# A change to a kernel

A Trainium2 kernel in raw Bass. Each change is traced through the code before it is run; then its result is given, and at the end why.

## The inputs

From the reference program:

~~~python
D_MODEL = 1024
BATCH = 1
SEQ = 512
DEPTH = 2
DEC_BATCH = 8
DEC_SEQ = 4
PAST_LEN = 4096
PAGE_SIZE = 128
N_MIXERS = 2
N_POOL_LAYERS = (DEPTH + N_MIXERS - 1) // N_MIXERS
N_LRU_LAYERS = DEPTH // N_MIXERS
POOL_GROUPS = 4
POOL_WINDOWS = (2, 4, 8, 16)
POOL_GW = D_MODEL // POOL_GROUPS
POOL_BUF = max(POOL_WINDOWS) - 1
LRU_WIDTH = D_MODEL
LRU_BLOCKS = 4
LRU_BW = LRU_WIDTH // LRU_BLOCKS
CONV_WIDTH = 4
LRU_C = 8.0
N_EXPERTS = 16
N_EXPERT_GROUPS = 4
EXPERTS_PER_GROUP = N_EXPERTS // N_EXPERT_GROUPS
TOP_K = 2
D_FF = 512
EPS = 1e-6
kernel_name = "hybrid_pool_rglru_shared_router_moe_adaln_step"
~~~

The reference program's inputs, by name, type and shape:

~~~text
x_prompt: float32 [1, 512, 1024]
x_sample: float32 [8, 4, 1024]
c_prompt: float32 [1, 1024]
c_sample: float32 [8, 1024]
state_pool_buf: float32 [1, 8, 15, 1024]
state_conv_buf: float32 [1, 8, 3, 1024]
state_lru_h: float32 [1, 8, 1024]
w_mod: float32 [2, 1024, 6144]
b_mod: float32 [2, 6144]
norm_g: float32 [2, 2, 1024]
pool_w: float32 [1, 4, 256, 256]
pool_scale: float32 [1, 1024]
lru_w_x: float32 [1, 1024, 1024]
lru_b_x: float32 [1, 1024]
lru_w_y: float32 [1, 1024, 1024]
lru_b_y: float32 [1, 1024]
conv_w: float32 [1, 4, 1024]
conv_b: float32 [1, 1024]
lru_w_a: float32 [1, 4, 256, 256]
lru_b_a: float32 [1, 1024]
lru_w_i: float32 [1, 4, 256, 256]
lru_b_i: float32 [1, 1024]
lru_lambda: float32 [1, 1024]
lru_w_out: float32 [1, 1024, 1024]
lru_b_out: float32 [1, 1024]
router_w: float32 [1024, 16]
router_b: float32 [16]
moe_w_gate: float32 [2, 16, 1024, 512]
moe_w_up: float32 [2, 16, 1024, 512]
moe_w_down: float32 [2, 16, 512, 1024]
final_g: float32 [1024]
~~~

## The kernel

This version passes the check below. Parts that the changes do not touch are left out, as marked.

~~~python
from contextlib import ExitStack
import concourse.bass as bass
from concourse import mybir
P = 128
ALU = mybir.AluOpType
ACT = mybir.ActivationFunctionType
F32 = mybir.dt.float32
BF16 = mybir.dt.bfloat16
I32 = mybir.dt.int32
AX = mybir.AxisListType.X
POOL_WINDOWS = (2, 4, 8, 16)
LRU_C = 8.0
EPS = 1e-6
BIG = 1e30
GELU = ACT.Gelu_apprx_tanh
def hybrid_trunk_kernel(nc, x_prompt, x_sample, c_prompt, c_sample, state_pool_buf, state_conv_buf, state_lru_h,
                        w_mod, b_mod, norm_g, pool_w, pool_scale, lru_w_x, lru_b_x, lru_w_y, lru_b_y,
                        conv_w, conv_b, lru_w_a, lru_b_a, lru_w_i, lru_b_i, lru_lambda, lru_w_out, lru_b_out,
# ... lines 19 to 21 left out
    _, S, D = x_prompt.shape
    NB, SS, _ = x_sample.shape
    NS = NB * SS
    T = S + NS
    DC = D // P
    NQ = 1 + NB
# ... lines 28 to 31 left out
    CH = CW - 1
    NE, F = moe_w_gate.shape[1], moe_w_gate.shape[3]
    FC = F // P
    NG = 4
    EG = NE // NG
    HALF = 512
    H2 = T // 2
    HP = S - H2
    NT = (T + P - 1) // P
    TW = [min(P, T - j * P) for j in range(NT)]
    NPT = S // P
    PLACES = 32
    GROUP_CAPS = [4] * 3 + [3] * 6 + [2] * 7
    GROUP_OF = [p for p, n in enumerate(GROUP_CAPS) for _ in range(n)]
    NTILE = len(GROUP_OF) // 4
    TILE_POS = [GROUP_OF[4 * t:4 * t + 4] for t in range(NTILE)]
    LAST_TILE = [max(t for t in range(NTILE) if p in TILE_POS[t]) for p in range(NE)]
    NOV = 10
    NL = NTILE + NOV
    RING = 6
    assert len(GROUP_CAPS) == NE and len(GROUP_OF) == 4 * NTILE
    UNIT = DC * HALF
    assert UNIT == FC * D and D == 2 * HALF and S == HALF and F == HALF
    CT = 4
    QW = P // CT
    BATCH = CT * HALF
    NBATCH = w_mod.shape[2] // BATCH
    PIECE = UNIT // 2
# ... lines 60 to 65 stand in the diff
    NOWHERE = 4000
    OF_PARITY = [(NTILE + 1 - b) // 2 for b in range(2)]
    STEPS = [(0, 0, 0), (0, 1, 0)]
    for t in range(NTILE):
        STEPS += [(1, h, t) for h in range(2)] + [(0, h, t + 1) for h in range(2) if t + 1 < NTILE] + [
            (2, h, t) for h in range(2)]
    FIRST_USE, LAST_USE = {}, {}
    for n, (part, h, t) in enumerate(STEPS):
        for p in TILE_POS[t]:
            FIRST_USE.setdefault((p, part, h), n)
            LAST_USE[p, part, h] = n
    LOADS = sorted(FIRST_USE, key=lambda u: (FIRST_USE[u], u))
    HELD = [[] for _ in range(XRING)]
    slots = [(n - XRING, x) for n, x in enumerate([MRING, MRING + 1, *range(MRING), *range(MRING + 2, XRING)])]
    for u in LOADS:
        slots.sort()
        x = slots.pop(0)[1]
        HELD[x].append(u)
        slots.append((LAST_USE[u], x))
    SLOT = {u: x for x in range(XRING) for u in HELD[x]}
    with ExitStack() as ctx:
        def sb(name, shape, dt=F32):
            return ctx.enter_context(nc.sbuf_tensor(name, shape, dt))
        def sem(name):
            return ctx.enter_context(nc.semaphore(name))
        WORK = 18688
        ring = [sb(f"ring{i}", [P, UNIT]) for i in range(RING)]
        xT = sb("xT", [P, DC, T])
        hT = sb("hT", [P, DC, T])
        work = sb("work", [P, WORK])
# ... lines 96 to 101 left out
        VEC = ["norm_g0", "norm_g1", "norm_g2", "norm_g3", "pool_scale", "final_g", "b_x", "b_y",
# ... lines 103 to 119 left out
        rstd = work[:, WORK - T:WORK]
# ... lines 121 to 140 left out
        bank = [ctx.enter_context(nc.psum_tensor(f"bank{i}", [P, HALF], F32)) for i in range(8)]
        def vec(name, c=None):
            n = VEC.index(name) if name in VEC else {"lam": len(VEC), "b_out": len(VEC) + 1}[name]
            return vecT[:, n * DC:(n + 1) * DC] if c is None else vecT[:, n * DC + c:n * DC + c + 1]
        piece = ([r[:, h * PIECE:(h + 1) * PIECE] for r in ring for h in range(2)]
                 + [hT[:, :, :].rearrange("p c t -> p (c t)")[:, h * PIECE:(h + 1) * PIECE] for h in range(2)]
                 + [work[:, 10496 + h * PIECE:10496 + (h + 1) * PIECE] for h in range(4)])
        assert len(piece) == XRING and 10496 + 4 * PIECE == WORK
        def area(at, n):
            return work[:, at:at + n], at + n
        xtok, at = area(0, NPT * D)
        xtok = xtok.rearrange("p (j d) -> p j d", j=NPT)
        xtok_s, at = area(at, D)
        rows, at = area(at, 5 * P)
        rows = rows.rearrange("p (n d) -> p n d", n=5)
        st_rows, at = area(at, 3 * D)
        st_rows = st_rows.rearrange("p (n d) -> p n d", n=3)
        craw, at = area(at, NQ * DC)
        pooledT, at = area(0, DC * T)
        pooledT = pooledT.rearrange("p (c t) -> p c t", c=DC)
        pw, at = area(at, 2 * NG * 256)
        pw = pw.rearrange("p (g k n) -> p g k n", g=NG, k=2)
        psum_a, at = area(at, 2 * S)
        psum_b, at = area(at, 2 * S)
        psum_a, psum_b = [x.rearrange("p (c t) -> p c t", c=2) for x in (psum_a, psum_b)]
        sbuf_n = 2 * NB * (PB + SS)
        spool_a, at = area(at, sbuf_n)
        spool_b, at = area(at, sbuf_n)
        spool_a, spool_b = [x.rearrange("p (c b t) -> p c b t", c=2, b=NB) for x in (spool_a, spool_b)]
        tail_rows, at = area(at, 2 * D)
        tail_rows = tail_rows.rearrange("p (n d) -> p n d", n=2)
        assert at <= 13312
        at = 0
        xg, xe, sg, hid, hidT, ys = [], [], [], [], [], []
        for b in range(2):
            for lst, n in ((xg, D), (xe, D), (sg, F), (hid, F), (hidT, F), (ys, D)):
                v, at = area(at, n)
                lst.append(v)
        xe = [x.rearrange("p (c t) -> p c t", c=DC) for x in xe]
        hidT = [x.rearrange("p (c t) -> p c t", c=FC) for x in hidT]
        route, at = area(at, 24 * NT * NE)
# ... lines 182 to 193 left out
        lt_f, lt_g = (flat[:, (15 + n) * NT * NE:(15 + n) * NT * NE + NL] for n in range(2))
        reached = flat[:, 18 * NT * NE:18 * NT * NE + 2 * NT * (NL + 1)].rearrange("p (i t) -> p i t", i=2 * NT)
        ov_le = flat[:, 22 * NT * NE:22 * NT * NE + NOV * NE].rearrange("p (t e) -> p t e", t=NOV)
        place_row, at = area(at, P)
        place_1h = work[:, 2 * D:2 * D + 2 * NT * P].rearrange("p (i s) -> p i s", i=2 * NT)
        rowof = work[:, 5 * D + 3 * F:5 * D + 3 * F + 2 * NT * NL].rearrange("p (i t) -> p i t", i=2 * NT)
        logitT = work[0:NE, D:D + T]
        assert 2 * NT * P <= 3 * F and 2 * NT * NL <= 3 * F
        htok = [ys[0], ys[1]]
        yl = [[work[:, (2 * j + k) * D:(2 * j + k + 1) * D] for k in range(2)] for j in range(NT)]
        ysum_c = [work[:, (2 * NT + b) * D:(2 * NT + b + 1) * D] for b in range(2)]
        x_row = [work[:, D:2 * D], work[:, 4 * D + 3 * F:5 * D + 3 * F]]
        gate_row = work[0:NS + 1, 5 * D + 4 * F:6 * D + 4 * F]
        x_last = [ring[3][:, j * D:(j + 1) * D] for j in range(NPT)] + [ring[4][:, 0:D]]
        gate_last = [ring[4][:, D:2 * D]] * NPT + [ring[4][:, 2 * D:3 * D]]
        final_row = ring[4][:, 3 * D:4 * D]
        assert at <= WORK
        at = 0
        e2, at = area(at, DC * T)
        xb = e2[:, 0:DC * (CH + S)].rearrange("p (c t) -> p c t", c=DC)
        e2 = e2.rearrange("p (c t) -> p c t", c=DC)
        xcT, at = area(at, DC * T)
        ybT, at = area(at, DC * T)
        xcT, ybT = [x.rearrange("p (c t) -> p c t", c=DC) for x in (xcT, ybT)]
        xbs, at = area(at, DC * NB * (CH + SS))
# ... lines 219 to 234 stand in the diff
        gate_rows = nc.dram_tensor("gate_rows", [NS + 1, D], F32).ap()
        piece_loaded = [sem(f"piece_loaded{i}") for i in range(XRING)]
        gate_sem = sem("stage_gate")
        vec_step = sem("vec_step")
        act_step = sem("act_step")
        pool_step = sem("pool_step")
        in_loaded = sem("in_loaded")
        state_loaded = sem("state_loaded")
        router_loaded = sem("router_loaded")
        small_loaded = sem("small_loaded")
        blocks_loaded = sem("blocks_loaded")
        poolw_loaded = sem("poolw_loaded")
        stored = sem("stored")
        copied = sem("copied")
        turned = sem("turned")
        turned_out = sem("turned_out")
        mod_used = sem("mod_used")
        mod_done = sem("mod_done")
        silu_c = sem("silu_c")
        mrow_copied = sem("mrow_copied")
        mod_evicted = sem("mod_evicted")
        sq_ready = sem("sq_ready")
        sq_summed = sem("sq_summed")
        mean_ready = sem("mean_ready")
        normed = sem("normed")
        chunk_ready = sem("chunk_ready")
        pooled_ready = sem("pooled_ready")
        mixed = sem("mixed")
        mixed_added = sem("mixed_added")
        tail_turned = sem("tail_turned")
# ... lines 265 to 270 stand in the diff
        gates_read = sem("gates_read")
        mult_done = sem("mult_done")
        waits_seen = sem("waits_seen")
        std_ready = sem("std_ready")
        power_ready = sem("power_ready")
        root_ready = sem("root_ready")
        lam_exp = sem("lam_exp")
        z_ready = sem("z_ready")
        o_done = sem("o_done")
        o_out = sem("o_out")
        o_added = sem("o_added")
        tails_ready = sem("tails_ready")
        gate_cols_ready = sem("gate_cols_ready")
        gate_row_stored = sem("gate_row_stored")
        x_rows_stored = [sem(f"x_rows_stored{b}") for b in range(2)]
        last_loaded = sem("last_loaded")
        last_gated = sem("last_gated")
        last_x = sem("last_x")
        last_squares = sem("last_squares")
        last_std = sem("last_std")
        y_ready = sem("y_ready")
        y_loaded = [sem(f"y_loaded{j}") for j in range(NT)]
        y_stored = sem("y_stored")
        ROUTE = ["turn", "turn_out", "rows_stored0", "rows_stored1", "list_ready", "y_scaled", "y_summed", "y_turned",
                 "y_added"]
        TILE = ["toks_ready", "yrows_ready", "gathered0", "gathered1", "tx_done", "xe_copied", "g_done", "u_done", "silu_done",
# ... lines 297 to 303 left out
        def loads_ahead(l, x):
            if l == 0:
                return DEPTH * NSL // MRING if x < MRING else 0
            return loads_ahead(0, x) + len(HELD[x]) + (1 if x < MRING and x % 2 == 0 else 0)
        block = ctx.enter_context(nc.Block())
        passed = {"pe": 0, "act": 0, "dve": 0, "pool": 0}
        def stage_end(eng, name):
            passed[name] += 1
            eng.drain().then_inc(gate_sem, 1)
# ... lines 313 to 335 left out
        def _(sp):
            def load_mod(l, parts):
                for i in parts:
                    u = l * NSL + i
                    b, k = i // SPB, i % SPB
                    if u >= MRING:
                        sp.wait_ge(mod_used, u - MRING + 1)
                    sp.dma_start(piece[u % MRING], w_mod[l][k * P:(k + 1) * P, b * BATCH:(b + 1) * BATCH]
                                 ).then_inc(piece_loaded[u % MRING], 16)
            def wait_used(l, u):
                p, part, h = u
                n = l * NTILE + LAST_TILE[p]
                if part < 2:
                    sp.wait_ge(ts[("g_done", "u_done")[part]], 2 * n + h + 1)
                else:
                    sp.wait_ge(ts["y_done"], 3 * n + 2 * h + 1)
            def load_piece(l, e, i, dst, loaded):
# ... lines 353 to 355 left out
                sp.dma_start(dst.rearrange("p (k n) -> p k n", k=kn), src[:, i % 2 * kn:(i % 2 + 1) * kn, :]
                             ).then_inc(loaded, 16)
            def load_moe(l):
                sp.wait_ge(rt[l]["order_ready"], l + 1)
                expert = {}
                for u in LOADS:
# ... lines 362 to 364 left out
                    if p not in expert:
                        expert[p] = sp.value_load(order[0:1, p:p + 1], min_val=0, max_val=NE - 1)
                    if n > 0:
                        wait_used(l, HELD[x][n - 1])
                    elif x < MRING:
                        if l == 0:
                            sp.wait_ge(mod_used, DEPTH * NSL - MRING + x + 1)
                        else:
                            sp.wait_ge(lru_used, x // 2 + 1)
                    elif x < MRING + 2:
                        sp.wait_ge(rt[l]["turn"], 2 * NT)
                    else:
                        sp.wait_ge(rt[l]["list_ready"], 2)
                        if l == 0:
                            sp.wait_ge(mod_done, DEPTH * NBATCH)
                    load_piece(l, expert[p], 2 * part + h, piece[x], piece_loaded[x])
            def wait_last_use(l, x):
                wait_used(l, HELD[x][-1])
            def load_overflow(l):
                sp.wait_ge(rt[l]["list_ready"], 2)
                n_ov = sp.value_load(ovinfo[0:1, NOV:NOV + 1], min_val=0, max_val=NOV)
                with sp.If(n_ov > 0):
                    sp.wait_ge(ts["y_done"], 3 * NTILE * (l + 1))
                    with sp.Fori(0, n_ov) as i:
                        e = sp.value_load(ovinfo[0:1, bass.ds(i, 1)], min_val=0, max_val=NE - 1)
                        for h in range(6):
                            load_piece(l, e, h, piece[h], ov[l]["loaded"])
                        sp.wait_ge(ov[l]["y_done"], (i + 1) * 3)
                        sp.sem_inc(waits_seen, 1)
            def load_lru(l):
                for j in range(NT):
                    sp.wait_ge(y_loaded[j], 32)
                s = 0
                for w in (lru_w_x, lru_w_y, lru_w_out):
                    for half in range(2):
                        wait_last_use(l, 2 * s)
                        wait_last_use(l, 2 * s + 1)
                        sp.dma_start(ring[s][:, :].rearrange("p (k n) -> p k n", k=DC),
                                     w[0].rearrange("(k p) n -> p k n", p=P)[:, :, half * HALF:(half + 1) * HALF]
                                     ).then_inc(piece_loaded[2 * s], 16)
                        s += 1
            load_small(sp, SMALL[1::2])
            sp.wait_ge(small_loaded, 16 * N_SMALL)
            load_mod(0, range(0, 2))
            sp.dma_start(xtok, x_prompt[0].rearrange("(j p) d -> p j d", p=P)).then_inc(in_loaded, 16)
            load_mod(0, range(2, NSL))
            sp.dma_start(new_pool_sample[0][:, 0:PB - SS, :], state_pool_buf[0][:, SS:PB, :]).then_inc(copied, 16)
            load_mod(1, range(NSL))
# ... lines 413 to 418 stand in the diff
                sp.wait_ge(x_rows_stored[b], 16 * ((NT + 1 - b) // 2))
            sp.wait_ge(gate_row_stored, 16)
            for x in (6, 7):
                wait_last_use(1, x)
            sp.dma_start(ring[3][:, :].rearrange("p (j d) -> p j d", j=NPT),
                         x_rows[0:S, :].rearrange("(j p) d -> p j d", p=P)).then_inc(last_loaded, 16)
            for x in (8, 9):
                wait_last_use(1, x)
            sp.dma_start(x_last[NPT][0:NS, :], x_rows[S:T, :]).then_inc(last_loaded, 16)
            sp.dma_start(gate_last[0], gate_rows[0].partition_broadcast(P)).then_inc(last_loaded, 16)
            sp.dma_start(gate_last[NPT][0:NS, :], gate_rows[1:NS + 1, :]).then_inc(last_loaded, 16)
            sp.dma_start(final_row, final_g.partition_broadcast(P)).then_inc(last_loaded, 16)
            for j in range(NT):
                w = TW[j]
                sp.wait_ge(y_ready, j + 1)
                dst = y_prompt[0, j * P:(j + 1) * P, :] if w == P else y_sample.rearrange("b s d -> (b s) d")
                sp.dma_start(dst, yl[j][0][0:w, :]).then_inc(y_stored, 16)
            sp.wait_ge(y_stored, 16 * NT)
            sp.wait_ge(copied, 16)
        @block.tensor
        def _(pe):
            def turn_rows(groups, n):
                for parts in groups:
                    if n >= 4:
                        pe.wait_ge(turned_out, n - 3)
# ... lines 444 to 449 left out
            def mod(n, parts=range(SPB)):
                bk = bank[5 + n % 2]
                for i in parts:
                    u = n * SPB + i
                    pe.wait_ge(piece_loaded[u % MRING], 16 * (u // MRING + 1))
# ... lines 455 to 480 left out
            def mean(n):
                pe.wait_ge(sq_summed, n + 1)
                for h in range(2):
                    pe.matmul(bank[h][:, 0:H2], mean_w[:, :], hT[:, 0, h * H2:(h + 1) * H2]).then_inc(mean_ready, 1)
# ... lines 485 to 490 left out
            def pool_mix():
                tail(3, lambda c: hT[:, c, S - PB:S])
                tail(0, lambda c: hT[:, c, S:T])
# ... lines 494 to 496 left out
                for g in range(NG):
                    pe.wait_ge(pooled_ready, g + 1)
                    for m in range(2):
# ... lines 500 to 505 left out
                        for k in range(2):
                            last = pe.matmul(bank[2][:, i * NS:(i + 1) * NS], pw[:, g, k, m * P:(m + 1) * P],
                                             pooledT[:, 2 * g + k, S:T], start=(k == 0), stop=(k == 1))
# ... lines 509 to 523 left out
            def wait_weights(l, t, part, h):
                for p in sorted(set(TILE_POS[t])):
                    x = SLOT[p, part, h]
                    pe.wait_ge(piece_loaded[x], 16 * (loads_ahead(l, x) + HELD[x].index((p, part, h)) + 1))
# ... lines 528 to 580 left out
            def logits(l, h):
                pe.wait_ge(router_loaded, 32)
                for c in range(DC):
                    if h == 0:
                        pe.wait_ge(chunk_ready, l * DC + c + 1)
                    last = pe.matmul(bank[2 + h][0:NE, 0:H2], rw[:, c, :], hT[:, c, h * H2:(h + 1) * H2],
# ... lines 587 to 589 left out
            def moe(l):
                r, q = rt[l], ts
                logits(l, 1)
                for j in range(NT):
                    w = TW[j]
                    for half in range(2):
# ... lines 596 to 598 left out
                        for c in range(4):
                            last = pe.transpose(bank[half][0:w, c * P:(c + 1) * P],
                                                hT[:, 4 * half + c, j * P:j * P + w], ident[:, :])
# ... lines 602 to 671 left out
                n_ov = pe.value_load(ovinfo[0:1, NOV:NOV + 1], min_val=0, max_val=NOV)
                with pe.If(n_ov > 0):
                    with pe.Fori(0, n_ov) as i:
                        pe.wait_ge(o["gathered0"], (i + 1) * 16)
                        tx(o, 0, i)
                        pe.wait_ge(o["xe_copied"], i * 2 + 2)
                        pe.wait_ge(o["loaded"], (i + 1) * 96)
                        for part in range(2):
                            widen_over(o, part)
                        pe.wait_ge(o["hid_done"], i + 1)
                        turn_hidden(o, 0, i)
                        pe.wait_ge(o["ht_copied"], i * 2 + 2)
                        down_over(o)
                stage_end(pe, "pe")
                if l == 1:
                    return
                for j in range(NT):
                    w = TW[j]
                    pe.wait_ge(r["y_summed"], j + 1)
                    if j >= 2:
                        pe.wait_ge(r["y_added"], j - 1)
                    for c in range(DC):
                        bk = 2 * (j % 2) + c // 4
                        last = pe.transpose(bank[bk][:, (c % 4) * P:(c % 4) * P + w],
                                            ysum_c[j % 2][0:w, c * P:(c + 1) * P], ident[0:w, 0:w])
# ... lines 697 to 720 stand in the diff
                        i = g * BC + m
                        if i >= 2:
                            pe.wait_ge(gates_read, i - 1)
                        for which in range(2):
                            for h in range(2):
                                for k in range(BC):
                                    last = pe.matmul(bank[4 * (i % 2) + 2 * which + h][:, 0:H2],
                                                     wai[:, which, g, k, m * P:(m + 1) * P],
# ... lines 729 to 734 stand in the diff
                def w_out(k, m):
# ... lines 736 to 742 stand in the diff
                pe.wait_ge(z_ready, DC + 1)
                for m in range(DC):
                    pe.wait_ge(o_out, m + 1 if m < 4 else DC + m - 3)
                    for k in range(DC):
                        last = pe.matmul(bank[m % 4][:, 0:H2], w_out(k, m), ybT[:, k, H2:T], start=(k == 0), stop=(k == DC - 1))
                    last.then_inc(o_done, 1)
                    if m % 4 == 3:
                        pe.drain().then_inc(lru_used, 1)
                    if m == 5:
                        pe.wait_ge(tails_ready, 1)
                        tail(6, lambda c: conv_tail[:, c, :])
                        tail(4, lambda c: h_tail[:, c, :])
                stage_end(pe, "pe")
            mean(0)
            stage_end(pe, "pe")
            pool_mix()
            mean(1)
            logits(0, 0)
            mod(3)
            mod_turn(3)
            stage_end(pe, "pe")
            moe(0)
            mean(2)
            stage_end(pe, "pe")
            lru()
# ... lines 768 to 772 left out
        def _(act):
            n_own = [0]
            n_stored = [0]
            def own(ins):
                n_own[0] += 1
                ins.then_inc(act_step, 1)
# ... lines 779 to 800 left out
            def norm(n, layer, which):
                for c in range(DC):
                    act.activation(hT[:, c, :], xT[:, c, :], ACT.Square).then_inc(sq_ready, 1)
                for h in range(2):
                    act.wait_ge(mean_ready, 2 * n + h + 1)
                    act.activation(rstd[:, h * H2:(h + 1) * H2], bank[h][:, 0:H2], ACT.Sqrt, bias=consts[:, 0:1]
                                   ).then_inc(std_ready, 1)
                for c in range(DC):
                    act.wait_ge(normed, n * DC + c + 1)
                    ins = act.activation(hT[:, c, 0:S], hT[:, c, 0:S], ACT.Identity,
                                         scale=gainT[:, layer, which, c, 0:1], bias=shiftT[:, layer, which, c, 0:1])
                    if which == 1:
                        ins.then_inc(chunk_ready, 1)
# ... lines 814 to 817 left out
            def tail_rows_out(w0, stores, n, bk=4):
                act.wait_ge(tail_turned, n)
                for half in range(2):
                    ins = act.copy(w0[:, half * HALF:(half + 1) * HALF], bank[bk + half][0:w0.shape[0], :])
                own(ins)
# ... lines 823 to 831 left out
            def last_rows(r):
                for j in range(NT + 2):
# ... lines 834 to 838 left out
                    if j >= 2:
# ... lines 840 to 844 left out
                        act.activation(small2[0:w, i:i + 1], small[0:w, i:i + 1], ACT.Sqrt, scale=1.0 / D,
                                       bias=consts[0:w, 0:1]).then_inc(last_std, 1)
            def moe(l):
                r, q = rt[l], ts
                act.wait_ge(r["logits_done"], l + 1)
                act.copy(logitT[:, 0:H2], bank[2][0:NE, 0:H2])
                act.copy(logitT[:, H2:T], bank[3][0:NE, 0:H2]).then_inc(r["logits_out"], 1)
                for j in range(NT):
# ... lines 853 to 858 left out
                    for half in range(2):
                        act.wait_ge(r["turn"], 2 * j + half + 1)
                        ins = act.copy(htok[j % 2][0:w, half * HALF:(half + 1) * HALF], bank[half][0:w, :])
                        ins.then_inc(r["turn_out"], 1)
# ... lines 863 to 867 left out
                else:
                    act.wait_ge(tail_turned, 5)
                    for half in range(2):
                        ins = act.copy(gate_row[:, half * HALF:(half + 1) * HALF], bank[5 + half][0:NS + 1, :])
                    own(ins)
# ... lines 873 to 910 left out
                            xe_copy(q, 1 - t % 2, n + 1, lambda: None if t == 0 else act.wait_ge(q["u_done"], n * 2))
                    tile(q, t % 2, n, t < 2, x_next,
                         lambda: None if t < 2 else act.wait_ge(q[f"scattered{t % 2}"], 16 * (l * OF_PARITY[t % 2] + t // 2)))
                o = ov[l]
                n_ov = act.value_load(ovinfo[0:1, NOV:NOV + 1], min_val=0, max_val=NOV)
                with act.If(n_ov > 0):
                    with act.Fori(0, n_ov) as i:
                        xe_copy(o, 0, i, lambda: None)
                        tile(o, 0, i, True, lambda: None, lambda: None)
                stage_end(act, "act")
                for j in range(NT):
                    w = TW[j]
                    for k in range(2):
                        act.dma_start(yl[j][k][0:w, :], y_rows[l][k * T + j * P:k * T + j * P + w, :]
                                      ).then_inc(y_loaded[j], 16)
                if l == 1:
                    last_rows(r)
                    return
                for j in range(NT):
                    w = TW[j]
                    act.wait_ge(y_loaded[j], 32 * (l + 1))
                    if j >= 2:
                        act.wait_ge(r["y_turned"], j - 1)
                    act.activation(ysum_c[j % 2][0:w, :], yl[j][0][0:w, :], ACT.Copy,
                                   scale=wts[0:w, 0, j:j + 1]).then_inc(r["y_scaled"], 1)
# ... lines 936 to 942 stand in the diff
                        if br == 0:
                            b_x = vec("b_x", m)
                            act.activation(xb[:, m, CH:CH + H2], b0[:, 0:H2], ACT.Identity, bias=b_x)
                            act.activation(xb[:, m, CH + H2:CH + S], b1[:, 0:HP], ACT.Identity, bias=b_x)
                            act.activation(xbs[:, m, :, CH:CH + SS], b1[:, HP:H2].rearrange("p (b s) -> p b s", b=NB),
                                           ACT.Identity, bias=b_x).then_inc(x_out, 1)
                        else:
                            act.activation(ybT[:, m, 0:H2], b0[:, 0:H2], GELU, bias=vec("b_y", m))
                            act.activation(ybT[:, m, H2:T], b1[:, 0:H2], GELU, bias=vec("b_y", m)).then_inc(x_out, 1)
                for i in range(DC):
                    act.wait_ge(gates_done, i + 1)
                    if i >= 2:
                        act.wait_ge(mult_done, i - 1)
                    a = aT[:, i, :]
                    for h in range(2):
                        at = slice(h * H2, (h + 1) * H2)
                        act.activation(a[:, at], bank[4 * (i % 2) + h][:, 0:H2], ACT.Tanh, scale=0.5,
                                       bias=half_b[:, 0, i:i + 1])
                        ins = act.activation(tanh_i[i % 2][:, at], bank[4 * (i % 2) + 2 + h][:, 0:H2], ACT.Tanh, scale=0.5,
                                             bias=half_b[:, 1, i:i + 1])
                    ins.then_inc(gates_read, 1)
                    act.wait_ge(gates_read, i + 1)
                    act.activation(e2[:, i, :], a, ACT.Exp, scale=kdec[:, 1, i:i + 1], bias=kdec[:, 1, i:i + 1])
                    act.activation(a, a, ACT.Exp, scale=kdec[:, 0, i:i + 1], bias=kdec[:, 0, i:i + 1]).then_inc(a_ready, 1)
# ... lines 967 to 972 stand in the diff
                    if i >= 2:
                        act.wait_ge(o_added, i - 1)
                    src = bank[m] if h == 0 else bank[m % 4]
                    n = (H2, HP)[h]
                    ins = act.activation(tanh_i[i % 2][:, 0:n], src[:, 0:n], ACT.Identity, scale=gateT[:, 1, 0, m, 0:1],
                                         bias=gbT[:, m, 0:1])
                    if h == 1:
                        ins = act.copy(small2[:, m * NS:(m + 1) * NS], src[:, HP:H2])
                    ins.then_inc(o_out, 1)
                    if i == DC + 5:
                        tail_rows_out(xcT_rows(0)[0:CH * NQ, :],
                                      [(new_conv_prompt[0, 0], 0, CH),
                                       (new_conv_sample[0].rearrange("b r d -> (b r) d"), CH, CH * NQ)], 3, 6)
                        tail_rows_out(xcT_rows(1)[0:NQ, :], [(new_h_prompt[0], 0, 1), (new_h_sample[0], 1, NQ)], 4, 4)
                stage_end(act, "act")
            norm(0, 0, 0)
# ... lines 989 to 996 stand in the diff
            moe(1)
        @block.vector
        def _(dve):
            n_own = [0]
            def own(ins):
                n_own[0] += 1
                ins.then_inc(vec_step, 1)
                dve.wait_ge(vec_step, n_own[0])
            def tt(out, a, b, op):
                own(dve.tensor_tensor(out, a, b, op))
            def spread(a, n):
                return a.unsqueeze(len(a.shape)).to_broadcast(list(a.shape) + [n])
            dve.memset(mean_w[:, :], 1.0 / D)
            dve.memset(scT[:, :, :], 0.0)
            dve.memset(ones_b[:, :], 1.0)
            dve.memset(consts[:, 0:1], EPS)
            dve.memset(consts[:, 1:2], 0.25)
            own(dve.memset(valid[:, :], 1.0))
            n = 0
            def out_copy(dst, src):
                dve.tensor_copy(dst, src).then_inc(turned_out, 1)
            dve.wait_ge(turned, 1)
            out_copy(bmodT[:, :], bank[0][:, 0:DEPTH * NM])
            dve.wait_ge(turned, 2)
            out_copy(vecT[:, 0:96], bank[1][:, 0:96])
# ... lines 1022 to 1026 left out
            lam = vec("lam")
# ... lines 1028 to 1046 left out
            dve.tensor_scalar(half_b[:, 0, :], vec("b_a"), 0.5, None, ALU.mult)
            dve.tensor_scalar(half_b[:, 1, :], vec("b_i"), 0.5, None, ALU.mult)
# ... lines 1049 to 1067 left out
            def gates(l, which):
                m0 = 3 * DC * which
                own(dve.tensor_copy(gateT[:, l, which], modT[:, m0 + 2 * DC:m0 + 3 * DC, :]))
                if l == 0 and which == 0:
                    tt(gateT[:, 0, 0], gateT[:, 0, 0], spread(vec("pool_scale"), NQ), ALU.mult)
                if l == 1 and which == 0:
                    tt(gbT[:, :, :], gateT[:, 1, 0], spread(vec("b_out"), NQ), ALU.mult)
# ... lines 1075 to 1078 left out
            out_copy(xT[:, :, S:T], bank[0][:, 0:DC * NS].rearrange("p (c t) -> p c t", c=DC))
# ... lines 1080 to 1091 left out
            def norm(n, layer, which):
                for c in range(1, DC):
                    dve.wait_ge(sq_ready, n * DC + c + 1)
                    if c < DC - 1:
                        tt(hT[:, 0, :], hT[:, 0, :], hT[:, c, :], ALU.add)
                    else:
                        dve.tensor_tensor(hT[:, 0, :], hT[:, 0, :], hT[:, c, :], ALU.add).then_inc(sq_summed, 1)
                for h in range(2):
                    dve.wait_ge(std_ready, 2 * n + h + 1)
                    own(dve.reciprocal(rstd[:, h * H2:(h + 1) * H2], rstd[:, h * H2:(h + 1) * H2]))
                for c in range(DC):
                    dve.tensor_tensor(hT[:, c, :], xT[:, c, :], rstd, ALU.mult).then_inc(normed, 1)
                dve.wait_ge(normed, (n + 1) * DC)
                h = seqs(hT[:, :, S:T])
# ... lines 1106 to 1110 left out
            def add_samples(src, layer, which):
                t = small[:, :].rearrange("p (c t) -> p c t", c=DC)
                tt(seqs(t), seqs(src), spread(gateT[:, layer, which, :, 1:NQ], SS), ALU.mult)
                tt(xT[:, :, S:T], xT[:, :, S:T], t, ALU.add)
            def pool_mix():
                for g, w in enumerate(POOL_WINDOWS):
                    h = hT[:, 2 * g:2 * g + 2, 0:S]
# ... lines 1118 to 1121 left out
                    own(dve.tensor_copy(spool_a[:, :, :, PB:PB + SS], seqs(hT[:, 2 * g:2 * g + 2, S:T])))
# ... lines 1123 to 1137 left out
                    dve.tensor_tensor(seqs(out[:, :, S:T]), s_dst[:, :, :, PB:PB + SS],
                                      seqs(hT[:, 2 * g:2 * g + 2, S:T]), ALU.subtract).then_inc(pooled_ready, 1)
# ... lines 1140 to 1177 left out
            def moe(l):
                r, q = rt[l], ts
                if l == 1:
                    dve.tensor_copy(gate_cols[:, :, 0:1], gateT[:, 1, 1, :, 0:1])
                    own(dve.tensor_copy(seqs(gate_cols[:, :, 1:NS + 1]), spread(gateT[:, 1, 1, :, 1:NQ], SS)))
                    dve.drain().then_inc(gate_cols_ready, 1)
# ... lines 1184 to 1242 left out
                for k in range(1, (T - 2 * PLACES + P - 1) // P):
# ... lines 1244 to 1265 left out
                dve.drain().then_inc(r["list_in"], 1)
# ... lines 1267 to 1270 left out
                own(dve.tensor_scalar(lt_g, lt_f, float(T), float(-T), ALU.is_ge, ALU.mult))
                tt(lt_f, lt_f, lt_g, ALU.add)
                own(dve.tensor_copy(tokl[:, :], lt_f))
                dve.drain().then_inc(r["list_ready"], 1)
# ... lines 1275 to 1278 left out
                dve.drain().then_inc(r["list_ready"], 1)
# ... lines 1280 to 1322 left out
                def add_tile(j):
# ... lines 1324 to 1326 left out
                    if w == P:
                        for c in range(DC):
                            ins = dve.scalar_tensor_tensor(xT[:, c, j * P:(j + 1) * P], bks[c // 4][:, c % 4, :],
                                                           gateT[:, l, 1, c, 0:1], xT[:, c, j * P:(j + 1) * P],
                                                           ALU.mult, ALU.add)
                        ins.then_inc(r["y_added"], 1)
# ... lines 1333 to 1346 left out
            def lru():
                xs = [small[:, :].rearrange("p (c t) -> p c t", c=DC), small2[:, :].rearrange("p (c t) -> p c t", c=DC)]
                dve.memset(xb[:, :, 0:CH], 0.0)
                own(dve.tensor_copy(xbs[:, :, :, 0:CH], convT[:, :, :].rearrange("p c (b r) -> p c b r", b=NB)))
                for m in range(DC):
                    dve.wait_ge(x_out, m + 1)
                    own(dve.tensor_scalar(xcT[:, m, 0:S], xb[:, m, 0:S], vec("cw0", m), vec("conv_b", m), ALU.mult, ALU.add))
                    for k in range(1, CW):
                        ins = dve.scalar_tensor_tensor(xcT[:, m, 0:S], xb[:, m, k:k + S], vec(f"cw{k}", m),
                                                       xcT[:, m, 0:S], ALU.mult, ALU.add)
                        own(ins)
                xc_s = seqs(xcT[:, :, S:T])
                t_s = seqs(xs[0])
                tt(xc_s, xbs[:, :, :, 0:SS], spread(spread(vec("cw0"), NB), SS), ALU.mult)
                for k in range(1, CW):
                    tt(t_s, xbs[:, :, :, k:k + SS], spread(spread(vec(f"cw{k}"), NB), SS), ALU.mult)
                    tt(xc_s, xc_s, t_s, ALU.add)
                tt(xcT[:, :, S:T], xcT[:, :, S:T], spread(vec("conv_b"), NS), ALU.add)
                own(dve.tensor_copy(conv_tail[:, :, 0:CH], xb[:, :, S:S + CH]))
                own(dve.tensor_copy(conv_tail[:, :, CH:CH * NQ].rearrange("p c (b r) -> p c b r", b=NB),
                                    xbs[:, :, :, SS:SS + CH]))
                dve.drain().then_inc(conv_done, 1)
                for i in range(DC):
                    g = i // BC
                    dve.wait_ge(gates_done, BC * (g + 1))
                    dve.wait_ge(gates_read, i + 1)
                    dve.scalar_tensor_tensor(xcT[:, i, :], tanh_i[i % 2], 1.0, xcT[:, i, :], ALU.add, ALU.mult
                                             ).then_inc(mult_done, 1)
# ... lines 1375 to 1381 stand in the diff
                    own(dve.tensor_tensor_scan(e2[:, i, 0:S], aT[:, i, 0:S], xcT[:, i, 0:S], 0.0, ALU.mult, ALU.add))
                    own(dve.tensor_copy(h_tail[:, i, 0:1], e2[:, i, S - 1:S]))
                    dve.wait_ge(x_out, DC + i + 1)
                    dve.tensor_tensor(ybT[:, i, 0:S], e2[:, i, 0:S], ybT[:, i, 0:S], ALU.mult).then_inc(z_ready, 1)
                a_s, b_s = seqs(aT[:, :, S:T]), seqs(xcT[:, :, S:T])
                prev = h0T[:, :, :]
                for s in range(SS):
                    cur = seqs(xs[1])[:, :, :, s]
                    tt(cur, a_s[:, :, :, s], prev, ALU.mult)
                    tt(cur, cur, b_s[:, :, :, s], ALU.add)
                    prev = cur
                own(dve.tensor_copy(h_tail[:, :, 1:NQ], prev))
                dve.tensor_tensor(ybT[:, :, S:T], xs[1], ybT[:, :, S:T], ALU.mult).then_inc(z_ready, 1)
                dve.drain().then_inc(tails_ready, 1)
                for i in range(2 * DC):
                    h, m = i // DC, i % DC
                    at = slice(h * H2, min(S, (h + 1) * H2))
                    dve.wait_ge(o_out, i + 1)
                    dve.tensor_tensor(xT[:, m, at], xT[:, m, at], tanh_i[i % 2][:, 0:at.stop - at.start], ALU.add
                                      ).then_inc(o_added, 1)
                add_samples(xs[1], 1, 0)
                tt(seqs(xT[:, :, S:T]), seqs(xT[:, :, S:T]), spread(gbT[:, :, 1:NQ], SS), ALU.add)
                stage_end(dve, "dve")
            norm(0, 0, 0)
            pool_mix()
# ... lines 1407 to 1413 left out
        def _(pool):
            def own(ins, sem_=pool_step):
                own.n += 1
                ins.then_inc(pool_step, 1)
# ... lines 1418 to 1425 left out
            own(pool.iota(row_number[:, NT:2 * NT], [[P, NT]], base=T + 1, channel_multiplier=1,
# ... lines 1427 to 1433 left out
            own(pool.affine_select(valid[:, :], valid[:, :], [[-P, NT]], ALU.is_gt, 0.0, base=T, channel_multiplier=-1))
            stage_end(pool, "pool")
            def moe(l):
# ... lines 1437 to 1444 left out
                def gather(q, b, n, t):
# ... lines 1446 to 1448 left out
                    pool.indirect_dma_start(xg[b], None, h_rows[l], bass.IndirectOffsetOnAxis(toks[b][:, :], 0),
                                            bounds_check=T - 1, oob_is_err=False).then_inc(q[f"gathered{b}"], 16)
                def scatter(q, b, n, t):
# ... lines 1452 to 1455 left out
                    pool.indirect_dma_start(y_rows[l], bass.IndirectOffsetOnAxis(yrows[b][:, :], 0), ys[b], None,
                                            bounds_check=2 * T - 1, oob_is_err=False).then_inc(q[f"scattered{b}"], 16)
# ... lines 1458 to 1495 left out
_INS = ['x_prompt', 'x_sample', 'c_prompt', 'c_sample', 'state_pool_buf', 'state_conv_buf', 'state_lru_h',
        'w_mod', 'b_mod', 'norm_g', 'pool_w', 'pool_scale', 'lru_w_x', 'lru_b_x', 'lru_w_y', 'lru_b_y',
        'conv_w', 'conv_b', 'lru_w_a', 'lru_b_a', 'lru_w_i', 'lru_b_i', 'lru_lambda', 'lru_w_out', 'lru_b_out',
# ... lines 1499 to 1501 left out
def kernel(**inputs):
# ... lines 1503 to 1508 left out
    for name in _INS:
        a = _np.ascontiguousarray(inputs[name])
        arrays[f"in_{name}_dram"] = a
        args.append(nc.dram_tensor(f"in_{name}_dram", a.shape, _mybir.dt.from_np(a.dtype), kind="ExternalInput").ap())
    for i, shape in enumerate(_OUTS):
        args.append(nc.dram_tensor(f"out_{i}_dram", shape, _mybir.dt.float32, kind="ExternalOutput").ap())
# ... lines 1515 to 1517 left out
~~~

## The check

Each version is built for the chip and then run in the instruction-level simulator with its race detector on. The run must end, and the outputs must be finite and agree with the reference within bounds. A version can fail by a data race, a semaphore race, a deadlock, NaN or inf, wrong values, a read of memory that it has not written, or a refusal by the build. The simulator fills memory that was never written with NaN and refuses most reads of bytes that still belong to an earlier tile. The race detector takes semaphore waits and drains, with what follows from them, as order. Queue order serves between TensorE's matmuls and transposes, except in the row-tile case below; on another engine it does not order a compute instruction's write after an earlier compute instruction's read, whatever the distance. It also counts as data races, when nothing orders them, two engines on one PSUM bank and 32-partition quadrant, reads included; two matmuls from different row tiles of one tiling mode into one bank and quadrant; and two Pool instructions in which different Q7 cores both read or both write the same 16 partitions, the cores being counted from each operand's start partition. A wait on an engine's compute instruction covers its earlier compute instructions. Most reads of SBUF or PSUM bytes last written under another tensor's name are refused, padding included.

## Change 1, to the kernel above

~~~diff
--- before.py
+++ after.py
@@ -60,6 +60,7 @@
     MRING = 2 * RING
     XRING = MRING + 6
     SPB = DC
+    LATE = 2
     assert PIECE == BATCH
     NSL = NBATCH * SPB
     assert NQ <= QW and DEPTH * NSL % MRING == 0
@@ -219,16 +220,13 @@
         xbs = xbs.rearrange("p (c b t) -> p c b t", c=DC, b=NB)
         NBLK, BW = lru_w_a.shape[1], lru_w_a.shape[2]
         BC = BW // P
-        wai, at = area(at, 2 * NBLK * BC * BW)
-        wai = wai.rearrange("p (w g k n) -> p w g k n", w=2, g=NBLK, k=BC)
-        tanh_i = []
-        for b in range(2):
-            v, at = area(at, T)
-            tanh_i.append(v)
-        assert at <= WORK, at
+        aT, at = area(at, DC * T)
+        aT = aT.rearrange("p (c t) -> p c t", c=DC)
+        assert at <= WORK and UNIT == 2 * NBLK * BC * BW
+        wai = ring[1][:, :].rearrange("p (w g k n) -> p w g k n", w=2, g=NBLK, k=BC)
+        tanh_i = [ring[0][:, b * T:(b + 1) * T] for b in range(2)]
         def xcT_rows(n):
             return xcT.rearrange("p c t -> p (c t)")[:, n * D:(n + 1) * D]
-        aT = hT
         h_rows = [nc.dram_tensor(f"h_rows{l}", [T, D], F32).ap() for l in range(DEPTH)]
         y_rows = [nc.dram_tensor(f"y_rows{l}", [2 * T, D], F32).ap() for l in range(DEPTH)]
         x_rows = nc.dram_tensor("x_rows", [T, D], F32).ap()
@@ -265,6 +263,7 @@
         x_done = sem("x_done")
         x_out = sem("x_out")
         lru_used = sem("lru_used")
+        y_raw = sem("y_raw")
         conv_done = sem("conv_done")
         gates_done = sem("gates_done")
         a_ready = sem("a_ready")
@@ -413,6 +412,9 @@
             load_moe(0)
             load_overflow(0)
             load_lru(0)
+            sp.wait_ge(lru_used, 2)
+            sp.dma_start(wai[:, 0], lru_w_a[0].rearrange("g (k p) n -> p g k n", p=P)).then_inc(blocks_loaded, 16)
+            sp.dma_start(wai[:, 1], lru_w_i[0].rearrange("g (k p) n -> p g k n", p=P)).then_inc(blocks_loaded, 16)
             load_moe(1)
             load_overflow(1)
             for b in range(2):
@@ -697,24 +699,25 @@
                     last.then_inc(r["y_turned"], 1)
                 stage_end(pe, "pe")
             def lru():
-                for br in range(2):
-                    for m in range(DC):
-                        i = br * DC + m
-                        s = 2 * br + m // 4
-                        if m % 4 == 0:
-                            pe.wait_ge(piece_loaded[2 * s], 16 * (loads_ahead(1, 2 * s)))
-                        if i >= 2:
-                            pe.wait_ge(x_out, i - 1)
-                        w = ring[s][:, :].rearrange("p (k n) -> p k n", k=DC)[:, :, (m % 4) * P:(m % 4 + 1) * P]
-                        for h in range(2):
-                            for k in range(DC):
-                                last = pe.matmul(bank[2 * (i % 2) + h][:, 0:H2], w[:, k, :], hT[:, k, h * H2:(h + 1) * H2],
-                                                 start=(k == 0), stop=(k == DC - 1))
-                        last.then_inc(x_done, 1)
-                        if m % 4 == 3:
-                            pe.drain().then_inc(lru_used, 1)
+                def branch(i):
+                    br, m = i // DC, i % DC
+                    s = 2 * br + m // 4
+                    if m % 4 == 0:
+                        pe.wait_ge(piece_loaded[2 * s], 16 * (loads_ahead(1, 2 * s)))
+                    w = ring[s][:, :].rearrange("p (k n) -> p k n", k=DC)[:, :, (m % 4) * P:(m % 4 + 1) * P]
+                    for h in range(2):
+                        for k in range(DC):
+                            last = pe.matmul(bank[2 * (i % 2) + h][:, 0:H2], w[:, k, :], hT[:, k, h * H2:(h + 1) * H2],
+                                             start=(k == 0), stop=(k == DC - 1))
+                    last.then_inc(x_done, 1)
+                    if m % 4 == 3:
+                        pe.drain().then_inc(lru_used, 1)
+                for i in range(2 * DC - LATE):
+                    if i >= 2:
+                        pe.wait_ge(x_out, i - 1)
+                    branch(i)
                 pe.wait_ge(blocks_loaded, 32)
-                pe.wait_ge(x_out, 2 * DC)
+                pe.wait_ge(x_out, 2 * DC - LATE)
                 pe.wait_ge(conv_done, 1)
                 for g in range(NBLK):
                     for m in range(BC):
@@ -729,6 +732,9 @@
                                                      xcT[:, BC * g + k, h * H2:(h + 1) * H2],
                                                      start=(k == 0), stop=(k == BC - 1))
                         last.then_inc(gates_done, 1)
+                pe.wait_ge(gates_read, DC - 1)
+                for i in range(2 * DC - LATE, 2 * DC):
+                    branch(i)
                 for s in (4, 5):
                     pe.wait_ge(piece_loaded[2 * s], 16 * (loads_ahead(1, 2 * s)))
                 pe.wait_ge(gates_read, DC)
@@ -736,7 +742,9 @@
                     return ring[4 + m // 4][:, :].rearrange("p (k n) -> p k n", k=DC)[:, k, (m % 4) * P:(m % 4 + 1) * P]
                 for k in range(DC):
                     pe.wait_ge(z_ready, k + 1)
-                    for m in range(DC):
+                    for m in [*range(4, DC), *range(4)] if k == 0 else range(DC):
+                        if k == 0 and m in (0, 2):
+                            pe.wait_ge(y_raw, m // 2 + 1)
                         ins = pe.matmul(bank[m][:, 0:H2], w_out(k, m), ybT[:, k, 0:H2], start=(k == 0), stop=(k == DC - 1))
                         if k == DC - 1:
                             ins.then_inc(o_done, 1)
@@ -936,7 +944,7 @@
                 stage_end(act, "act")
             def lru():
                 for br in range(2):
-                    for m in range(DC):
+                    for m in range(DC - LATE * br):
                         i = br * DC + m
                         act.wait_ge(x_done, i + 1)
                         b0, b1 = bank[2 * (i % 2)], bank[2 * (i % 2) + 1]
@@ -967,6 +975,10 @@
                 for i in range(DC):
                     act.wait_ge(power_ready, i + 1)
                     act.activation(e2[:, i, :], e2[:, i, :], ACT.Sqrt, bias=consts[:, 1:2]).then_inc(root_ready, 1)
+                for n in range(LATE):
+                    m = DC - LATE + n
+                    act.wait_ge(y_raw, n + 1)
+                    act.activation(ybT[:, m, :], ybT[:, m, :], GELU, bias=vec("b_y", m)).then_inc(x_out, 1)
                 for i in range(2 * DC):
                     h, m = i // DC, i % DC
                     act.wait_ge(o_done, i + 1)
@@ -989,8 +1001,6 @@
             pool_mix()
             norm(1, 0, 1)
             moe(0)
-            act.dma_start(wai[:, 0], lru_w_a[0].rearrange("g (k p) n -> p g k n", p=P)).then_inc(blocks_loaded, 16)
-            act.dma_start(wai[:, 1], lru_w_i[0].rearrange("g (k p) n -> p g k n", p=P)).then_inc(blocks_loaded, 16)
             norm(2, 1, 0)
             lru()
             norm(3, 1, 1)
@@ -1375,7 +1385,15 @@
                     dve.wait_ge(a_ready, i + 1)
                     dve.tensor_scalar(e2[:, i, :], e2[:, i, :], 1.0, -0.25, ALU.min, ALU.mult).then_inc(power_ready, 1)
                 dve.wait_ge(mult_done, DC)
+                def copy_raw(n):
+                    i = 2 * DC - LATE + n
+                    dve.wait_ge(x_done, i + 1)
+                    for h in range(2):
+                        ins = dve.tensor_copy(ybT[:, i - DC, h * H2:(h + 1) * H2], bank[2 * (i % 2) + h][:, 0:H2])
+                    ins.then_inc(y_raw, 1)
                 for i in range(DC):
+                    if i < LATE:
+                        copy_raw(i)
                     dve.wait_ge(root_ready, i + 1)
                     own(dve.memset(e2[:, i, 0:1], 0.5))
                     tt(xcT[:, i, :], xcT[:, i, :], e2[:, i, :], ALU.mult)
~~~

### Trace

1. Hunks in order.
- `LATE = 2`, a constant.
- `aT` leaves `hT` for `work`, `wai` becomes a view of `ring[1]`, and `tanh_i` becomes two views of `ring[0]`.
- New semaphore `y_raw`.
- SP waits on `lru_used` and issues the two `wai` loads (`blocks_loaded`).
- PE runs 14 branch steps, the gates, then steps 14 and 15 (banks 0-3, `x_done`, `lru_used`).
- The k = 0 output order becomes 4..7, 0..3, with waits on `y_raw`.
- ACT evicts 14 steps, then does two in-place GELUs on `ybT` (`x_out`).
- The ACT `wai` loads are removed.
- DVE gains `copy_raw`: PSUM to `ybT`, incrementing `y_raw`.

2. Space. T = 544, DC = 8, H2 = 272. `e2`, `xcT` and `ybT` take 4352 each, so 13056. `xbs` is 8*8*7 = 448, giving 13504. `aT` ends at 17856, against WORK = 18688, and `rstd` starts at 18144, so it is untouched. UNIT is 8*512 = 4096 and 2*4*2*256 = 4096, so the assert holds. `tanh_i` uses 1088 of the 4096 elements of `ring[0]`. Everything fits.

3. Can the `wai` load overwrite `ring[1]` while it still holds x weights? `branch(i)` uses s = 0 for i = 0..3 and s = 1 for 4..7. `pe.drain().then_inc(lru_used, 1)` fires at i = 3 (1), 7 (2), 11 (3) and 15 (4). SP's `sp.wait_ge(lru_used, 2)` therefore follows the drain after the last read of `ring[1]`. The earlier fill of that slot was awaited by PE at i = 4 through `piece_loaded[2]`. PE reads `wai` after `blocks_loaded` 32, the full count of both DMAs, as the Trainium skill's DMA page asks (only the full 16 per DMA means landed). The new loads do not touch `piece_loaded`, so `loads_ahead` stays right. Both views carry the ring tensor's own name.

4. Does SP's new wait close a cycle? By then `load_lru` has issued all six ring loads. PE's steps 0..7 need slots 0 and 1 and ACT's `x_out`, none of which needs SP further. No cycle.

5. Layer 1's expert loads wait only for `lru_used >= x // 2 + 1`: 1 for `ring[0]`, 2 for `ring[1]`. Could they land over `tanh_i` or `wai`? Taken alone those counts are too small. But `load_moe(1)` opens with `sp.wait_ge(rt[l]["order_ready"], l + 1)`. Also, the first two pieces in `LOADS` take slots 12 and 13, because `slots` starts with MRING and MRING + 1, and those wait for `rt[l]["turn"]` at 2*NT. PE reaches those transposes only in `moe(1)`, after `logits(l, 1)`, which needs layer 1's normed rows. DVE computes those after its last `tanh_i` read (`o_added`), and PE's `wai` reads are older still. SP issues in order, so later pieces follow. That closes both rings. `aT` lies under pieces 14..17, loaded even later, after `list_ready`.

6. First writes of the moved buffers. ACT writes `tanh_i[0]` after `gates_done` >= 1. That PE increment follows all reads of `ring[0]` (i = 0..3). `aT` at 13504..17856 held layer 0 expert pieces that PE read in `moe(0)`, and the same wait covers those. Each half of `aT` is written by Tanh before Exp reads it, so no unwritten bytes are consumed.

7. Is `hT` still whole at steps 14 and 15? The old gate loop overwrote it through `aT = hT`; now `aT` is separate, so the printed recurrent code leaves `hT` alone. The next printed writer is ACT's Square in `norm(3)`. ACT first waits `o_done`, incremented by PE instructions after the late matmuls. The write after read is ordered.

8. PSUM at the late steps. Gates use `bank[4 * (i % 2) + 2 * which + h]`: even i banks 0-3, odd i banks 4-7. Gate 0 starts after `x_out` >= 14, meaning steps 0..13 are evicted, including 12 (banks 0, 1) and 13 (banks 2, 3). Step 14 writes banks 0, 1 and step 15 banks 2, 3, both after `gates_read` >= 7, so gate 6 has been read. Gate 7 stays in banks 4-7, where ACT may still be reading it: different banks. Steps 14 and 15 have m = 6 and 7, s = 3; that weight wait was made at i = 12.

9. DVE evicts with `dve.wait_ge(x_done, i + 1)`: 15 for banks 0, 1, then 16 for banks 2, 3. Counting `x_done` one per step gives 16. While DVE reads banks 0, 1, PE may write 2, 3. Single-source fp32 PSUM reads into SBUF are legal for VectorE. Only the second copy increments `y_raw`, which covers the first.

10. The output pass with k = 0: m = 4..7 write banks 4-7 after `gates_read` 8. At m = 0, `y_raw` >= 1 frees banks 0 and 1; at m = 2, `y_raw` >= 2 frees 2 and 3. For k = 1 the list is again 0..7, after z_ready 2, and `start=(k == 0)` still opens each bank once. Every `o_done` still comes at k = 7 in order m = 0..7.

11. Is there a deadlock among the four waits? DVE trip 0 waits `x_done` 15, and PE reaches that after `gates_read` 7. ACT's gate loop needs `gates_done` and `mult_done`, which DVE supplies in its earlier loop. Then z_ready 1 lets PE run banks 4-7 and the m = 0 and 1 matmuls, stopping at m = 2 until DVE's trip 1 copies step 15. PE has already issued step 15 by then, so DVE moves. ACT finishes the eight Sqrts from `power_ready`, all incremented before this loop, then takes `y_raw` 1 and 2. DVE at i = 6 waits `x_out` 15 and at i = 7 waits 16, which the two GELUs raise. Middle trip i = 3 wants 12, already reached. The order is acyclic.

12. `ybT` chunks 6 and 7: DVE writes all 544 columns as 272 + 272, ACT applies GELU in place after `y_raw`, and DVE multiplies after `x_out`. Bytes 11968..13056 earlier held layer 0's `ysum_c[1]` and expert data; PE's reads of those precede `x_done`. `vec("b_y", m)` with m = DC - 2 + n picks 6 and 7, so the value equals the former PSUM-source GELU. The sample product comes after `x_out` 16.

13. `tanh_i` reuse in ACT's output loop: trips 0 and 1 follow `power_ready` and `y_raw`, DVE instructions later than every multiplication (`dve.wait_ge(mult_done, DC)` precedes `copy_raw`). Later trips wait `o_added`. Ordered.

14. Weighing: no fault survives. The riskiest new access is the layer 1 expert load into `ring[0]`, whose `lru_used` threshold no longer covers `tanh_i`; `sp.wait_ge(rt[l]["order_ready"], l + 1)` closes it, with the `turn` wait of slot 12 behind it. Next are banks 0-3 at the late steps, closed by `pe.wait_ge(gates_read, DC - 1)` and the `y_raw` waits. What remains is the left-out lines. The forecast is that the version should pass.

Verdict before the run: it passes the check (chance of passing: 89 in 100).

### Result

The version passed the check. It also gave the right result on a Trainium2 chip.

## Why change 1 passed

A near version failed with a data race:

~~~text
RaceCondition: Single-core race (core 0)
READ(hT) without proper synchronization with prior op WRITE(hT) which is Activation instruction #246, but this READ is only synchronized with Activation instructions through #244.
Prior Instruction I-5577 : ACT Activation out=[dt.float32@hT_set+3264:[[4352, 128], [1, 544]]] in=[dt.float32@hT_set+3264:[[4352, 128], [1, 544]], dt.float32@kdec_set+6:[[16, 128], [1, 1]], dt.float32@kdec_set+6:[[16, 128], [1, 1]], 0] func=ActivationFunctionType.Exp  update:S[a_ready]++1
[cut]
~~~

From that version to this one:

~~~diff
--- before.py
+++ after.py
@@ -221,14 +221,11 @@
         NBLK, BW = lru_w_a.shape[1], lru_w_a.shape[2]
         BC = BW // P
-        wai, at = area(at, 2 * NBLK * BC * BW)
-        wai = wai.rearrange("p (w g k n) -> p w g k n", w=2, g=NBLK, k=BC)
-        tanh_i = []
-        for b in range(2):
-            v, at = area(at, T)
-            tanh_i.append(v)
-        assert at <= WORK, at
+        aT, at = area(at, DC * T)
+        aT = aT.rearrange("p (c t) -> p c t", c=DC)
+        assert at <= WORK and UNIT == 2 * NBLK * BC * BW
+        wai = ring[1][:, :].rearrange("p (w g k n) -> p w g k n", w=2, g=NBLK, k=BC)
+        tanh_i = [ring[0][:, b * T:(b + 1) * T] for b in range(2)]
         def xcT_rows(n):
             return xcT.rearrange("p c t -> p (c t)")[:, n * D:(n + 1) * D]
-        aT = hT
         h_rows = [nc.dram_tensor(f"h_rows{l}", [T, D], F32).ap() for l in range(DEPTH)]
         y_rows = [nc.dram_tensor(f"y_rows{l}", [2 * T, D], F32).ap() for l in range(DEPTH)]
@@ -416,4 +413,7 @@
             load_overflow(0)
             load_lru(0)
+            sp.wait_ge(lru_used, 2)
+            sp.dma_start(wai[:, 0], lru_w_a[0].rearrange("g (k p) n -> p g k n", p=P)).then_inc(blocks_loaded, 16)
+            sp.dma_start(wai[:, 1], lru_w_i[0].rearrange("g (k p) n -> p g k n", p=P)).then_inc(blocks_loaded, 16)
             load_moe(1)
             load_overflow(1)
@@ -1002,6 +1002,4 @@
             norm(1, 0, 1)
             moe(0)
-            act.dma_start(wai[:, 0], lru_w_a[0].rearrange("g (k p) n -> p g k n", p=P)).then_inc(blocks_loaded, 16)
-            act.dma_start(wai[:, 1], lru_w_i[0].rearrange("g (k p) n -> p g k n", p=P)).then_inc(blocks_loaded, 16)
             norm(2, 1, 0)
             lru()
~~~

The easiest place to break is the deferral of branch steps 14 and 15. `branch(i)` reads every `hT` chunk, and PE now reaches these steps after only `pe.wait_ge(gates_read, DC - 1)`. ACT increments `gates_read` at its last Tanh of trip 6, before that trip's two Exps, so 7 promises nothing about them.

The near version kept `aT = hT`. Its message names the `Exp` at `hT_set+3264`, and 3264 = 6 * 544 is chunk 6. The read was synchronized only through ACT #244 and the write is #246: Tanh, `e2` Exp, `a` Exp in that order fits. The reader is not named in the printed part; a late matmul is likely. By then earlier chunks also hold decays, so the late branch would have multiplied wrong data as well (not run separately).

The line that keeps it right is `aT, at = area(at, DC * T)`: the gate loop no longer writes `hT`. Room comes from moving `wai` and `tanh_i` into rings. In the kernel before the change the alias was safe because all 16 steps came first and PE waited for `x_out` 16 before any gate.

The deciding rule comes from the check and the message: a wait covers an engine's work only through the incrementing instruction.

The trace in hindsight. Step 7 decided it: "now `aT` is separate" closes the hazard that the near version hit, though step 14 ranks other accesses as riskiest.

Step 5 is false where it says "`aT` lies under pieces 14..17": piece 14 spans 10496 to 12544, while `aT` spans 13504 to 17856, so it lies under pieces 15..17. The conclusion stands, since those share the `list_ready` wait. Step 12 calls 11968..13056 bytes; they are fp32 columns of `work`, and its conclusion stands as well.

Step 5 also leaned on left-out lines: `logits(l, 1)` prints no `chunk_ready` wait (that wait is under `h == 0`), and the increment of `order_ready` is not printed. The pass settles the doubt of step 14 about left-out lines for the simulator; the chip run gave right results.

To carry over. When a consumer is moved behind a loop that reuses its input buffer through an alias, check that every writer of the alias is ordered after it; a semaphore raised midway through a trip does not cover the later instructions of that trip.
